# A change to a kernel

A Trainium2 kernel in raw Bass. Each change is traced through the code before it is run; then its result is given, and at the end why.

## The inputs

From the reference program:

~~~python
D_MODEL = 1024
BATCH = 1
SEQ = 256
DEPTH = 2
CHUNK = 64
MEM_LEN = 256
Q_BLOCK = 128
N_MIXERS = 2
DA_HEADS = 6
DA_HEAD_DIM = 64
DA_WIDTH = DA_HEADS * 2 * DA_HEAD_DIM
HG_HEADS = 6
HG_KEY_DIM = 128
HG_VAL_DIM = 128
HG_KEY_WIDTH = HG_HEADS * HG_KEY_DIM
HG_VAL_WIDTH = HG_HEADS * HG_VAL_DIM
MEM_HEADS = 4
MEM_HEAD_DIM = 64
MEM_WIDTH = MEM_HEADS * MEM_HEAD_DIM
MIX_WIDTH = DA_WIDTH + MEM_WIDTH
D_FF_DENSE = 2816
N_EXPERTS = 8
TOP_K = 2
D_FF_EXPERT = 3584
EPS = 1e-6
MASK_VALUE = -1e30
N_A = (DEPTH + 1) // 2
N_B = DEPTH // 2
F32 = jnp.float32
RET_HEADS = 4
RET_DK = 256
RET_DV = 512
RET_CHUNK = 128
MLA_HEADS = 8
MLA_NOPE = 128
MLA_ROPE = 64
MLA_V = 128
MLA_Q_RANK = 256
MLA_KV_RANK = 256
ATTN_Q_BLOCK = 128
MOBA_HEADS = 16
MOBA_DH = D_MODEL // MOBA_HEADS
MOBA_BLOCK = 256
MOBA_TOPK = 3
MOBA_Q_CHUNK = 32
ROPE_THETA = 10000.0
LN_EPS = 1e-5
RMS_EPS = 1e-6
NEG = -1e30
DN_ALPHA = (2.0 * DEPTH) ** 0.25
DN_BETA = (8.0 * DEPTH) ** -0.25
N_ODD = DEPTH // 2
def setup_inputs(seed=0):
    out = dict(first_inputs(seed))
    for name, value in second_inputs(seed + 1).items():
        if name != "x":
            out[name + "_2"] = value
    for name, value in third_inputs(seed + 2).items():
        if name != "x":
            out[name + "_3"] = value
    return out
def setup_inputs(seed=0):
    import zlib
    import numpy as np
    out = dict(_drawn_inputs(seed))
    spreads = {}
    factors = {'a_mem_norm': 8.0,
     'b_out_norm': 3.324,
     'b_mem_norm': 8.0,
     'q_norm_even_2': 8.0,
     'kv_norm_even_2': 8.0,
     'norm_post_3': 2.958,
     'mlstm_conv_b_3': 2.692}
    for name, (base, spread) in spreads.items():
        noise = np.random.default_rng([zlib.crc32(name.encode()), seed]).standard_normal(out[name].shape)
        drawn = base * np.exp(spread * noise) if base else spread * noise
        out[name] = __import__('jax').numpy.asarray(drawn.astype(out[name].dtype))
    for name, factor in factors.items():
        out[name] = (out[name] * factor).astype(out[name].dtype)
    return out
~~~

## The kernel

This version passes the check below. Parts that the changes do not touch are left out, as marked.

~~~python
from contextlib import ExitStack, contextmanager
import numpy as np
import concourse.bass as bass
from concourse import mybir
F32 = mybir.dt.float32
F32R = mybir.dt.float32r
I32 = mybir.dt.int32
U32 = mybir.dt.uint32
ACT = mybir.ActivationFunctionType
ALU = mybir.AluOpType
AX_X = mybir.AxisListType.X
ds = bass.ds
P = 128
S = 256
TT = S // P
D = 1024
DC = D // P
SLOTS = 3
SLOT = 4096
# ... lines 20 to 42 left out
    sums, masks = [np.where(j > tt, 1.0, 0.0)], []
# ... lines 44 to 66 left out
    end = np.arange(n_cmp) * 16 + 31
# ... lines 68 to 72 left out
    rows, at = [], {}
    def add(key, name, offset, n):
        at[key] = sum(r[2] for r in rows)
# ... lines 76 to 92 left out
COLUMN_ROWS, COL = column_table()
# ... lines 94 to 96 left out
class Order:
    def __init__(self, eng, sem):
        self.eng, self.sem, self.n = eng, sem, 0
    def __call__(self, instruction):
        instruction.then_inc(self.sem, 1)
        self.n += 1
        self.eng.wait_ge(self.sem, self.n)
class Stage:
    def __init__(self, nc, block, stack, sems):
        self.nc, self.block, self.stack, self.sems, self.n = nc, block, stack, sems, 0
    def sem(self, name):
        s = self.stack.enter_context(self.nc.semaphore(name, num=self.sems[self.n]))
        self.n += 1
        return s
@contextmanager
def stage(k, name):
    nc = k.nc
    with ExitStack() as stack:
        with nc.Block(no_gpsimd_drain=True) as block:
            if k.used_sems:
                @block.gpsimd
                def _(pool):
                    pool.sem_clear(k.used_sems)
            sems = STAGE_SEMS[k.stages % 2]
            st = Stage(nc, block, stack, sems)
            st.name = name
            yield st
        k.stages += 1
        k.used_sems = range(sems[0], sems[0] + st.n) if st.n else None
# ... lines 126 to 139 left out
    r.acc, r.n, r.tiles, r.rows, r.loads, r.bias = acc, n, tiles, rows, loads or whole, bias
# ... lines 141 to 168 left out
        self.jobs = []
# ... lines 170 to 173 left out
        self.at = 0
# ... lines 175 to 189 left out
    def place(self, r, i, j):
        m, per = Fields(), r.per_turn
        m.r, m.j, m.i = r, j, i
        m.p = i * per + j
        m.number = i * per + (r.first + j)
        m.slot = (r.first + j) % SLOTS
        m.uses = i * (per // SLOTS) + (r.first + j) // SLOTS
        m.landed = 32 * (m.uses + 1 - r.elsewhere)
        group = r.group + j // r.acc
        m.bank, m.before = group % SLOTS, i + group // SLOTS
        m.halves = i * (per * r.parts) + (r.halves + j * r.parts)
        m.pairs = i * (per * (r.parts == 2)) + (r.pairs + j * (r.parts == 2))
        m.buffer = (r.halves + j * r.parts) % 2
        m.parts_before, m.panels_before = (r.parts, m.number - 1) if j or nonzero(i) else r.split_before
        return m
# ... lines 205 to 225 left out
        end = min(nxt + SLOTS, len(self.flat))
# ... lines 227 to 273 left out
    def each_with_next(self, eng, runs, prepare, body, side, evict_first=False):
# ... lines 275 to 358 left out
    def stage(self, name, side=None, extra=(), source=(), features=None, norm=False, heads=None,
              first_turns=0, last_turns=0, spare="six"):
        k, nc, runs = self.k, self.k.nc, self.jobs[self.at]
# ... lines 362 to 402 left out
            def _(sp):
                for dst, src in extra:
                    sp.dma_start(dst, src).then_inc(extra_loaded, 16)
                self.ahead(sp)
                if extra:
                    sp.wait_ge(extra_loaded, 16 * len(extra))
                for step in steps.get("sp", ()):
                    step()
# ... lines 411 to 440 left out
            def _(act):
                self.each_with_next(act, runs, lambda m, halves=(0, 1): self.round_weights(act, m, halves),
                                    lambda m: evict(act, m, "act"), steps.get("act", {}))
            @st.block.vector
            def _(dve):
                self.each_with_next(dve, runs, lambda m, halves=(0, 1): self.rest_of_weights(dve, m, halves),
                                    lambda m: evict(dve, m, "dve"), steps.get("dve", {}), evict_first=norm)
            if "pool" in steps:
                @st.block.gpsimd
                def _(pool):
                    for step in steps["pool"]:
                        step()
        self.at += 1
def turn_identity(k, n, bank):
    for _ in range(n):
        k.nc.tensor.transpose(k.ps[:, bank, 0:P], k.ident[:, :], k.ident[:, :])
# ... lines 457 to 491 left out
        at = x[:, :, ds(p * 512, 512)]
# ... lines 493 to 498 left out
def features_of(k, st, banks, x, out, gain=None, shift=None):
    nc = k.nc
    turned, high_ready, split = st.sem("turned"), st.sem("high_ready"), st.sem("features_split")
# ... lines 502 to 549 left out
def layer_scales(k, st, halves, w_gain, w_bias, moments=True):
# ... lines 551 to 583 left out
    first, last_ = halves[0] + 2, halves[1] + 2
# ... lines 585 to 591 left out
    bank = k.stream.place(run_, 0, halves[1]).bank
# ... lines 593 to 617 left out
def scales_of(k, st, eps=1e-6):
# ... lines 619 to 692 left out
        root_ready, scaled = st.sem("root_ready"), st.sem("scaled")
        transposed, dve_order = st.sem("transposed"), st.sem("dve_order")
# ... lines 695 to 703 left out
            def _(pool):
                nc.gpsimd.memset(zeros, 0.0).then_inc(zeroed, 1)
                pool.wait_ge(zeroed, 1)
# ... lines 707 to 754 left out
        def _(pe):
            if gain is not None:
                pe.wait_ge(scaled, TT)
            for c in range(DC):
                for t in range(TT):
                    last = nc.tensor.transpose(k.ps[:, c // 2, (c % 2) * S + t * P:(c % 2) * S + (t + 1) * P],
                                               y[:, t, c * P:(c + 1) * P], k.ident[:, :])
                if c % 2:
                    last.then_inc(transposed, 1)
def feature_norm(k, name, x, heads, per, out, tmp, eps, pieces, center=False, gain=None, one_gain=None, shift=None,
                 gate=None):
# ... lines 766 to 769 left out
        root_ready, dve_order, scaled = st.sem("root_ready"), st.sem("dve_order"), st.sem("scaled")
# ... lines 771 to 872 left out
def head_steps(k, st, parts, gain, tmp, gate=None):
# ... lines 874 to 898 left out
    def sums():
# ... lines 900 to 953 left out
def unit(scores, values, scale=1.0, mask=None, causal=False, n=S, factor=None, floor=False):
    u = Fields()
    u.scores, u.values, u.scale, u.mask, u.n, u.factor, u.floor = scores, values, scale, mask, n, factor, floor
# ... lines 957 to 962 left out
def attention(k, name, groups, work, last_turns=0, scaled=True):
# ... lines 964 to 973 left out
    with stage(k, name) as st:
        scores_ready, neg_max_ready, exp_done = st.sem("scores_ready"), st.sem("neg_max_ready"), st.sem("exp_done")
        norms_ready, transposed, pt_ready = st.sem("norms_ready"), st.sem("transposed"), st.sem("pt_ready")
        values_done, out_read, dve_order = st.sem("values_done"), st.sem("out_read"), st.sem("dve_order")
# ... lines 978 to 980 left out
        def _(pe):
            for s in range(n_units + 3):
# ... lines 983 to 991 left out
                if 2 <= s <= n_units + 1:
# ... lines 993 to 999 left out
                    for b, rows, first_token, to in u.blocks:
                        for t, at, n in sorted(u.tiles):
                            if t * P < first_token:
                                continue
                            turned = k.ps[0:rows, 2 + m % 2, to + t * P - first_token:to + (t + 1) * P - first_token]
# ... lines 1005 to 1094 left out
        def _(act):
            for s in range(n_units + 4):
                if s < n_units:
# ... lines 1098 to 1103 left out
                    for t, at, n in u.tiles:
                        last = nc.scalar.activation(exps[:, s % 4, at:at + n], scores_of(s)[:, at:at + n], ACT.Exp,
                                                    bias=k.soft[:, s % 2, t:1 + t], scale=u.scale,
# ... lines 1107 to 1151 left out
def modulation_sums(k, st, w, v):
    nc = k.nc
    loaded = [nc.alloc_semaphore(f"ada_loaded{i}") for i in range(3)]
    used, order = st.sem("ada_used"), st.sem("ada_order")
    rows = w["w_ada_3"].rearrange("(k p) c -> p k c", p=P)
    def request(i):
        g, q = divmod(i, 4)
        if i >= 3:
            nc.gpsimd.wait_ge(used, i - 2)
        nc.gpsimd.dma_start(v.ada_parts[i % 3],
                            rows[:, 2 * q:2 * q + 2, g * 512:(g + 1) * 512]).then_inc(loaded[i % 3], 16)
    def add(i):
        g, q = divmod(i, 4)
        total, part = v.ada_sums[:, g, :], v.ada_parts[i % 3]
        nc.vector.wait_ge(loaded[i % 3], 16 * (i // 3 + 1))
        for j in range(2):
            factor = k.c_cols[:, 2 * q + j:2 * q + j + 1]
            if q == 0 and j == 0:
                last = nc.vector.tensor_scalar(total, part[:, j, :], factor, None, ALU.mult)
            else:
                last = nc.vector.scalar_tensor_tensor(total, part[:, j, :], factor, total, ALU.mult, ALU.add)
            if j == 0:
                last.then_inc(order, 1)
# ... lines 1175 to 1181 stand in the diff
    gu, per = r.gu, r.per_turn
    assert r.experts == 1 or (per % SLOTS == 0 and gu % 2 == 0)
# ... lines 1184 to 1191 left out
    def with_next(e, prepare, panel):
        last = isinstance(e, int) and e == r.experts - 1
        for c in range(per):
            if c + 1 < per or not last:
                prepare(stream.place(r, e, c + 1))
            else:
                stream.first_of_next(prepare)
            panel(c)
    with stage(k, name) as st:
# ... lines 1201 to 1207 stand in the diff
        @st.block.sync
        def _(sp):
            for dst, src in extra:
                sp.dma_start(dst, src).then_inc(extra_loaded, 16)
            stream.ahead(sp)
            if extra:
                sp.wait_ge(extra_loaded, 16 * len(extra))
        if beside:
            @st.block.gpsimd
            def _(pool):
                for i in range(24):
                    request(i)
        @st.block.tensor
        def _(pe):
            for c in range(DC):
                turn(c)
            def expert(e):
                for c in range(per):
                    m = stream.place(r, e, c)
                    for h in range(2):
# ... lines 1228 to 1243 left out
                        else:
# ... lines 1245 to 1248 left out
                            for f in range(rows):
                                for t in range(TT):
                                    for i, (src, w) in enumerate(passes):
                                        last = nc.tensor.matmul(k.ps[:, 4 + 2 * t + h, :],
                                                                src[:, f0 + f, t * P:(t + 1) * P], w[:, f, :],
                                                                start=(f0 + f == 0 and i == 0),
# ... lines 1255 to 1261 stand in the diff
                def panel(c):
                    if c < gu:
# ... lines 1264 to 1278 left out
        def _(dve):
            def expert(e):
                def panel(c):
                    if c < gu:
# ... lines 1283 to 1291 left out
                        nc.vector.tensor_tensor(tile(hidden[1]), raw[:, c % 2, :], tile(hidden[0]).bitcast(F32),
                                                ALU.subtract).then_inc(hidden_ready, 1)
# ... lines 1294 to 1296 left out
                for c in range(per):
                    if c + 1 < per:
                        stream.rest_of_weights(dve, stream.place(r, e, c + 1))
# ... lines 1300 to 1306 left out
            for c in range(DC):
                low(c)
            stream.open_stage(lambda m, halves: stream.rest_of_weights(dve, m, halves))
            expert(0)
            stream.first_of_next(lambda m, halves: stream.rest_of_weights(dve, m, halves))
            scales()
    stream.at += 1
EXPERTS, GATE_PANELS, DOWN_PANELS = 8, 14, 7
PANELS = GATE_PANELS + DOWN_PANELS
RANK_TILES = [2 if S * 2 // (r + 1) > P else 1 for r in range(EXPERTS)]
# ... lines 1317 to 1363 left out
    both = pair("picked_both", 14336, 16)[:, :, 0:TURNED_ROOM]
    v.turned = (both[:, 0:DC, :], both[:, DC:2 * DC, :])
# ... lines 1366 to 1386 left out
    v.chosen, v.place, v.at, v.share = (a(20864 + 16 * i, 2, 8) for i in range(4))
    v.counts, v.ranks, v.order_f = (a(20928 + 8 * i, 1, 8)[:, 0, :] for i in range(3))
def routed_experts(k, v, x, final_gain):
    nc, stream = k.nc, k.stream
    r = stream.jobs[stream.at][0]
    first = stream.place(r, 0, 0)
# ... lines 1393 to 1428 left out
    def turns(e, c):
        return (e - (e > TURNED_RANK)) * GATE_PANELS + c
# ... lines 1431 to 1451 left out
    def buffer_free(eng, g, h):
        before = used_before(g, h)
        if g == 0:
            eng.wait_ge(k.panel_used, r.first)
        elif before and before[1] == 0:
            eng.wait_ge(k.first_half_used, r.pairs + before[0] + 1)
        elif before:
            eng.wait_ge(k.panel_used, r.first + before[0] + 1)
# ... lines 1460 to 1473 left out
    with stage(k, "experts") as st:
        dve_order, exp_ready, exps_done = st.sem("dve_order"), st.sem("exp_ready"), st.sem("exps_done")
# ... lines 1476 to 1479 left out
        turned, slots_ready = st.sem("turned"), st.sem("slots_ready")
        silu_ready, product_ready = st.sem("silu_ready"), st.sem("product_ready")
        transposed, hidden_high, hidden_ready = st.sem("transposed"), st.sem("hidden_high"), st.sem("hidden_ready")
        y_high, y_ready, returned, added = st.sem("y_high"), st.sem("y_ready"), st.sem("returned"), st.sem("added")
# ... lines 1484 to 1503 left out
        def _(sp):
            sp.wait_ge(order_ready, 1)
            numbers = {}
            for g, (e, c) in enumerate(order):
# ... lines 1508 to 1515 left out
                for h in range(2):
                    cols = slice(h * (SLOT // 2), (h + 1) * (SLOT // 2))
                    if g >= SLOTS:
                        sp.wait_ge(k.lo_ready, r.halves + 2 * (g - SLOTS) + h + 1)
                    sp.dma_start(k.ring[:, m.slot, cols].unsqueeze(1),
                                 src[:, :, cols]).then_inc(half_loaded[m.slot][h], 16)
# ... lines 1522 to 1753 left out
        def _(act):
# ... lines 1755 to 1916 left out
            nc.scalar.activation(k.stat[:, 2:4], k.stat[:, 0:2], ACT.Sqrt, scale=1.0 / D,
                                 bias=k.eps(1e-6)).then_inc(root_ready, 1)
        @st.block.vector
        def _(dve):
# ... lines 1921 to 1945 left out
            def pick(e):
                n = room(e)
                hi, lo = (v.eighth_picked[:, :, 0:n], v.eighth_picked[:, :, n:2 * n]) if eighth(e) else picked(e)
                for i, (d0, d1) in enumerate(fills(e)):
                    dve.wait_ge(picked_high, fills_before(e) + i + 1)
                    nc.vector.tensor_tensor(lo[:, d0:d1, :],
                                            k.ps[:, fill_bank(e, i), 0:(d1 - d0) * n].rearrange("p (c n) -> p c n", n=n),
                                            hi[:, d0:d1, :].bitcast(F32), ALU.subtract).then_inc(picked_ready, 1)
            def sums(e, c):
# ... lines 1955 to 1971 left out
            def hidden_parts(e, c):
                n = tiles(e)
                dve.wait_ge(hidden_high, (e - WHOLE_RANKS) * GATE_PANELS + c + 1)
                if turned_rank(e):
# ... lines 1976 to 1978 left out
                    nc.vector.tensor_tensor(rest, v.products[c % 2][:, :, P:TURNED_ROOM],
                                            hi[:, :, P:TURNED_ROOM].bitcast(F32), ALU.subtract).then_inc(hidden_ready, 1)
                    return
                nc.vector.tensor_tensor(v.hidden[n][1][:, 2 * c:2 * c + 2, :],
                                        k.ps[:, 3, 0:2 * n * P].rearrange("p (c n) -> p c n", c=2),
                                        v.hidden[n][0][:, 2 * c:2 * c + 2, :].bitcast(F32),
                                        ALU.subtract).then_inc(hidden_ready, 1)
# ... lines 1986 to 1994 left out
            def add(e):
# ... lines 1996 to 2005 left out
                if e != EIGHTH - 1:
                    last.then_inc(added, 1)
            def down_parts(e, n):
                dve.wait_ge(down_high, e * DOWN_PANELS + n + 1)
                hi, lo = v.down_parts[n % 2]
                nc.vector.tensor_tensor(lo, v.hidden_whole[:, 4 * n:4 * n + 4, :], hi.bitcast(F32),
                                        ALU.subtract).then_inc(down_ready, 1)
# ... lines 2013 to 2022 left out
            def eighth_parts(n):
                dve.wait_ge(eighth_high, n + 1)
                parts = v.eighth_parts[n % 2]
                nc.vector.tensor_tensor(parts[:, :, EIGHTH_ROOM:P], v.eighth_hidden[:, 4 * n:4 * n + 4, :],
                                        parts[:, :, 0:EIGHTH_ROOM].bitcast(F32), ALU.subtract).then_inc(eighth_split, 1)
# ... lines 2028 to 2045 left out
            nc.vector.tensor_copy(w[:, :, 3], w[:, :, 0]).then_inc(exp_ready, 1)
# ... lines 2047 to 2155 left out
        def _(sp):
            for dst, src in pairs:
                sp.dma_start(dst, src).then_inc(loaded, 16)
            sp.wait_ge(loaded, 16 * len(pairs))
LAM_INIT = 0.8 - 0.6 * float(np.exp(-0.3 * 0))
HEADS1 = 6
MEM_HEADS = 4
def plan_block1(k, w):
# ... lines 2164 to 2168 left out
    v.alibi, v.work, v.tmp, v.rows = a(9216, 6, S + P), a(12288, 6), a(13312, 6), a(14848, 5, P)
    v.dense_hidden = (k.pair_part("dense_hidden_hi", 4096, 22), k.pair_part("dense_hidden_lo", 9728, 22))
    v.dense_gated, v.dense_raw = a(15360, 2, 512), a(16384, 2, 512)
    v.q, v.fz, v.i_tok, v.g = a(4096, 6), a(5632, 2, 768), a(7168, 2, 768), a(8704, 6)
    v.log_f, v.kT, v.qm_b = v.fz, a(10240, 6), a(11776, 2)
    v.levels, v.level_masks, v.decays = a(12288, 9, P), a(13440, 8, P), a(14464, 16, P)
    v.qe, v.ke, v.attn, v.cross = a(16512, 14, P), a(18304, 14, P), a(20096, 6, P), a(0, 4, P)
    v.k_tok, v.tmp_b, v.work_b = a(14464, 2, 768), a(16000, 6), a(17536, 6)
    v.ada_parts = [a(2048, 2, 512), a(3072, 2, 512), a(0, 2, 512)]
    v.ada_sums = a(17536, 6, 512)
    plan_routed(k, v)
    v.mem_pairs = [(k.pair_part("mem_a_hi", 4096, 8), k.pair_part("mem_a_lo", 12288, 8)),
                   (k.pair_part("mem_b_hi", 14336, 8), k.pair_part("mem_b_lo", 16384, 8))]
    v.cat_parts = (v.cat, k.pair_part("cat_hi", 4096, 8), k.pair_part("cat_lo", 2048, 8))
    s = k.stream
    runs = []
    for i, m in enumerate("ab"):
        kv = w[f"{m}_w_mem_kv"]
        runs.append(run("FT", kv, 0, v.mem_pairs[i], by_halves(half_features(v.km[i]), half_tokens(v.vm[i])),
                        halves="FT"))
    s.add(runs)
# ... lines 2190 to 2211 left out
def setup(k, w, c, v):
# ... lines 2213 to 2220 left out
    with stage(k, "setup") as st:
# ... lines 2222 to 2226 left out
        def _(sp):
            for t in range(TT):
                sp.dma_start(v.mem_tok[:, t, :], w["mem"][t * P:(t + 1) * P, :]).then_inc(mem_loaded, 16)
            sp.dma_start(k.ident[:, :], c["ident"]).then_inc(ident_loaded, 16)
            k.stream.load_range(sp, 0, 2)
            sp.dma_start(k.x[:, :, :], w["x"].rearrange("(t p) d -> p t d", p=P)).then_inc(k.x_loaded, 16)
            for dst, name in small:
                sp.dma_start(dst[:, :], c[name]).then_inc(k.small_loaded, 16)
            k.stream.load_range(sp, 2, SLOTS)
        @st.block.scalar
        def _(act):
            act.dma_start(k.cols[:, 0:N_COLS], w["columns"]).then_inc(columns_loaded, 16)
            for i, name in enumerate(("a_lam_q1", "a_lam_k1", "a_lam_q2", "a_lam_k2")):
                act.dma_start(lam[:, i, :], w[name].flatten().partition_broadcast(P)).then_inc(k.lam_loaded, 16)
            act.wait_ge(mean_ready, 1)
            nc.scalar.activation(k.stat[:, 4:6], k.stat[:, 2:4], ACT.Sqrt).then_inc(root_ready, 1)
            k.stream.round_weights(act, first_panel, (0,))
        @st.block.tensor
        def _(pe):
            pe.wait_ge(ident_loaded, 16)
            turn_identity(k, 24, 0)
# ... lines 2248 to 2272 left out
def second_memory(k, st, v, steps):
    nc = k.nc
    first = k.stream.place(k.stream.jobs[0][0], 0, 0)
# ... lines 2276 to 2285 left out
    def low():
        for c in range(DC):
            nc.vector.wait_ge(second_high, 2 * (c // 2) + 2)
            nc.vector.scalar_tensor_tensor(low_b[:, c, :], chunk(c), gain(c), high_b[:, c, :].bitcast(F32), ALU.mult,
                                           ALU.subtract).then_inc(second_split, 1)
# ... lines 2291 to 2299 left out
    def lambda_exps():
        nc.scalar.wait_ge(lam_sums, 1)
        nc.scalar.activation(k.small[:, 2:4], k.small[:, 0:2], ACT.Exp).then_inc(lam_exps, 1)
# ... lines 2303 to 2318 left out
def memory_groups(k, qm, km, vm, cat):
    groups = []
    for h in range(MEM_HEADS):
        r = 64 * (h % 2)
        u = unit([(qm[r:r + 64, h // 2, :], km[r:r + 64, h // 2, :])],
# ... lines 2324 to 2372 stand in the diff
    with stage(k, "hgrn_attention") as st:
# ... lines 2374 to 2379 stand in the diff
        def score_bank(m):
            return 2 + 2 * (m % 2)
        @st.block.tensor
        def _(pe):
            def exponents(m):
# ... lines 2385 to 2387 left out
                for b in range(2):
                    last = nc.tensor.matmul(k.ps[:, b, :], v.log_f[:, t, h * P:(h + 1) * P],
# ... lines 2390 to 2404 left out
            for m in range(n):
# ... lines 2406 to 2410 left out
                for lv in range(7):
                    nc.tensor.matmul(k.ps[:, first + lv // 4, (lv % 4) * P:(lv % 4 + 1) * P], halves(m, v.ke)[:, lv, :],
                                     halves(m, v.qe)[:, lv, :], start=True, stop=True)
                last = nc.tensor.matmul(k.ps[:, first + 1, 3 * P:4 * P], v.kT[:, h, t * P:(t + 1) * P],
                                        v.q[:, h, t * P:(t + 1) * P], start=True, stop=True)
                if t:
                    cross = v.cross[:, (h % 2) * 2:(h % 2) * 2 + 2, :]
                    last = nc.tensor.matmul(k.ps[:, 6, 0:P], cross[:, 0, :], cross[:, 1, :], start=True, stop=True)
                last.then_inc(scores_done, 1)
                if m + 2 < n:
# ... lines 2421 to 2427 stand in the diff
            def copy_out(h):
                act.wait_ge(out_ready, h + 1)
                nc.scalar.activation(v.cat[:, h, :], k.ps[:, 7, (h % 2) * S:(h % 2 + 1) * S], ACT.Copy).then_inc(out_read, 1)
            for m in range(n):
                act.wait_ge(sums_ready, m + 1)
                if m >= 2:
                    act.wait_ge(decayed, m - 1)
                nc.scalar.activation(v.decays[:, (m % 2) * 8:(m % 2) * 8 + 8, :].rearrange("p l t -> p (l t)"),
                                     k.ps[:, 0:2, :].rearrange("p b n -> p (b n)"),
                                     ACT.Exp).then_inc(exp_done, 1)
                if m % 2 and m > 2:
                    copy_out((m - 3) // 2)
            copy_out(HEADS1 - 1)
        @st.block.vector
        def _(dve):
            o = Order(dve, dve_order)
            def decay(m):
# ... lines 2445 to 2453 left out
                cross = v.cross[:, (h % 2) * 2:(h % 2) * 2 + 2, :]
                if t == 0:
                    nc.vector.tensor_tensor(cross[:, 0:1, :], e[:, 0:1, :], k1, ALU.mult).then_inc(decayed, 1)
                else:
                    nc.vector.tensor_tensor(cross[:, 1:2, :], e[:, 7:8, :], q1, ALU.mult).then_inc(decayed, 1)
            def mask(m):
# ... lines 2460 to 2464 left out
                o(nc.vector.tensor_tensor(scores, scores, v.level_masks.rearrange("p l t -> p (l t)"), ALU.mult))
                a = v.attn[:, (h % 2) * 3:(h % 2) * 3 + 3, :]
# ... lines 2467 to 2470 left out
            decay(0)
            for m in range(n):
# ... lines 2473 to 2478 stand in the diff
                             (k.c_cols[:, 0:8], w["c_3"].flatten().rearrange("(k p) -> p k", p=P))],
            features=(v.mem_tok, v.mem_pairs[0], lambda i: column(k, "a_mem_norm", i)),
            side=lambda st: second_memory(k, st, v, input_scales(k, st)))
    s.stage("in_a", features=(k.x, k.h, lambda i: column(k, "a_norm_mix", i)))
    groups = []
    for h in range(HEADS1):
# ... lines 2485 to 2492 left out
    s.stage("out_a", heads=lambda st: head_steps(k, st, v.cat_parts, column(k, "a_subln"), v.tmp), side=lambda st: residual_scales(k, st), norm=True, last_turns=36, spare="unused")
    swiglu(k, "dense", k.x, k.h, v.dense_hidden, v.dense_gated, v.dense_raw,
# ... lines 2495 to 2502 stand in the diff
            extra=[(v.gain_row, w["moe_norm"].partition_broadcast(P))])
    s.stage("router", features=(k.x, k.h, lambda i: column(k, "moe_norm", i)),
            side=lambda st: router_steps(k, st, v, k.x, v.gain_row), extra=[(v.slot_numbers, c["slots"])])
    routed_experts(k, v, k.x, w["final_norm"].flatten().partition_broadcast(P))
RET_HEADS, RET_DV = 4, 512
# ... lines 2508 to 2522 left out
    v.angle, v.turned, v.cos, v.sin = a(12288, 3), k.xn.rearrange("p t (c n) -> p (t c) n", n=S)[:, 0:4, :], a(18432, 3), a(19200, 3)
# ... lines 2524 to 2545 left out
    scale = (MLA_NOPE + MLA_ROPE) ** -0.5
# ... lines 2547 to 2566 left out
def rotation_tables(k, st, w, v):
# ... lines 2568 to 2579 left out
    def request():
# ... lines 2581 to 2587 left out
    def turns():
        o(nc.vector.tensor_scalar(cos, angle, 1.0 / two_pi, None, ALU.mult))
        o(nc.vector.tensor_scalar(cos, cos, magic, None, ALU.add))
        o(nc.vector.tensor_scalar(cos, cos, magic, None, ALU.subtract))
    def remainders():
        for part in (c1, c2, c3):
# ... lines 2594 to 2605 left out
def rotation(k, st, pieces, partner, cos, sin, turned, first, tables_ready=None):
    nc = k.nc
    j = cos.shape[1]
    runs = k.stream.jobs[k.stream.at]
    flat = [(r, p) for r in runs for p in range(r.count)]
    turned_ready, turned_used, rotated = st.sem("turned_ready"), st.sem("turned_used"), st.sem("rotated")
    def turn(i):
        x, panel = pieces[i]
        if panel is not None:
            m = k.stream.place(flat[panel][0], 0, flat[panel][1])
            nc.tensor.wait_ge(k.group_read[m.bank], m.before + 1)
# ... lines 2617 to 2622 left out
    def rotate_(i):
# ... lines 2624 to 2635 left out
        nc.vector.tensor_tensor(grouped(turned[:, 0:n, :]), grouped(banks), tabled(sin), ALU.mult).then_inc(turned_used, 1)
# ... lines 2637 to 2639 left out
        nc.vector.tensor_tensor(x, x, turned[:, 0:n, :], ALU.add).then_inc(rotated, 1)
# ... lines 2641 to 2650 left out
def latent_norm(k, st, v):
# ... lines 2652 to 2654 left out
    ones, root = k.diag[:, 0, :], k.norm_row[:, 0:512]
    halves = v.mq_mkv.rearrange("p (h g) n -> p h g n", h=2)
    def prepare():
        nc.vector.tensor_scalar(ones, k.ones[:, :], 1.0 / (2 * P), None, ALU.mult).then_inc(ones_ready, 1)
    def squares():
        nc.scalar.activation(v.qm_squares, v.mq_mkv, ACT.Square).then_inc(squared, 1)
    def sums():
# ... lines 2662 to 2668 left out
    def roots():
        nc.scalar.wait_ge(sums_ready, 1)
        nc.scalar.activation(root, k.ps[:, 6, :], ACT.Sqrt, bias=k.eps(1e-6)).then_inc(root_ready, 1)
# ... lines 2672 to 2683 left out
def retention_norm(k, st, v, latent_root_ready):
# ... lines 2685 to 2687 left out
    order, scaled = st.sem("order"), st.sem("scaled")
# ... lines 2689 to 2694 left out
    def prepare():
        nc.vector.tensor_scalar(k.ones_n[:, :], k.ones[:, :], 1.0 / (4 * P), None, ALU.mult).then_inc(ones_ready, 1)
    def total(y, bank):
# ... lines 2698 to 2700 left out
    def sums(h):
# ... lines 2702 to 2705 left out
        total(head(v.cat, h), 7).then_inc(sums_ready, 1)
    def centre(h):
        nc.vector.wait_ge(sums_ready, h + 1)
        nc.vector.tensor_tensor(head(v.cat, h), head(v.cat, h), spread(k.ps[:, 7, 0:S]), ALU.subtract).then_inc(centred, 1)
# ... lines 2710 to 2735 left out
def mla_steps(k, st, v):
    first = 2
    end = first + RET_HEADS + 1
    lat_prepare, lat_squares, lat_sums, lat_roots, lat_finish, lat_ready, lat_root_ready = latent_norm(k, st, v)
    prepare, sums, centre, squares, square_sums, roots, finish, root_ready = retention_norm(k, st, v, lat_root_ready)
    turns = rotation(k, st, [(v.kpe, None), (v.qpe, 4)], k.half_rot, v.cos[:, 2:3, :], v.sin[:, 2:3, :],
# ... lines 2742 to 2795 left out
        def _(dve):
            for h in range(RET_HEADS):
                dve.wait_ge(scores_ready, h + 1)
                if h >= 2:
                    dve.wait_ge(out_ready, h - 1)
                nc.vector.tensor_tensor(v.weights[:, 2 * (h % 2):2 * (h % 2) + 2, :],
                                        k.ps[:, h % 2, :].rearrange("p (b n) -> p b n", b=2),
                                        v.decay[:, 2 * h:2 * h + 2, :], ALU.mult).then_inc(decayed, 1)
        @st.block.scalar
        def _(act):
            for h in range(RET_HEADS):
                act.wait_ge(out_ready, h + 1)
                nc.scalar.activation(v.cat[:, 4 * h:4 * h + 4, :].rearrange("p c n -> p (c n)"),
                                     k.ps[:, 4 + 2 * (h % 2):6 + 2 * (h % 2), :].rearrange("p b n -> p (b n)"),
                                     ACT.Copy).then_inc(out_read, 1)
def block2(k, w, c, v, extra=()):
# ... lines 2812 to 2823 left out
    s.stage("out_even", source=v.cat_parts, first_turns=26, last_turns=72,
            side=lambda st: layer_scales(k, st, (2, 5), w["ln_g_2"][0], w["ln_b_2"][0])[0])
# ... lines 2826 to 2847 left out
    v.decays, v.sqk, v.probs_t = v.ya, a(11840, 8), a(13936, 8)
# ... lines 2849 to 2912 left out
    steps, at = {}, 0
# ... lines 2914 to 2918 left out
def causal_conv(k, st, x_pad, out, taps, key, work, rounds, counts, bias=None, ready=None):
    n = out.shape[1]
    engine, sems = k.nc.vector, {}
# ... lines 2922 to 2925 left out
    for c, _, t1 in work:
# ... lines 2927 to 2956 left out
    act_order, dve_order = st.sem("act_order"), st.sem("dve_order")
    act_in_turn, dve_in_turn = Order(nc.scalar, act_order), Order(nc.vector, dve_order)
    gates = k.stream.place(k.stream.jobs[k.stream.at][1], 0, 0)
    def logs():
        nc.scalar.wait_ge(k.group_read[gates.bank], gates.before + 1)
        t1 = th(f.pos)
        act_in_turn(nc.scalar.activation(t1, f.f_gate, ACT.Abs))
        act_in_turn(nc.scalar.activation(t1, t1, ACT.Exp, scale=-1.0))
        nc.scalar.activation(t1, t1, ACT.Ln, bias=1.0).then_inc(logs_ready, 1)
# ... lines 2966 to 3005 left out
        dve_order, scores_ready, probs_ready = st.sem("dve_order"), st.sem("scores_ready"), st.sem("probs_ready")
# ... lines 3007 to 3009 left out
        def _(act):
            nc.scalar.activation(neg_stab, neg_stab, ACT.Exp)
            for h in range(LSTM_HEADS):
                for i in range(2 * h, 2 * h + 2):
                    last = nc.scalar.activation(v.decays[:, i, :], v.decays[:, i, :], ACT.Exp, bias=neg_m[:, i:i + 1])
                last.then_inc(exp_done, 1)
            for s in range(LSTM_HEADS + 1):
                if s < LSTM_HEADS:
                    act.wait_ge(transposed, s + 1)
                    nc.scalar.activation(two(v.probs_t, s), k.ps[:, s, :], ACT.Copy).then_inc(pt_ready, 1)
                if s >= 1:
                    act.wait_ge(out_ready, s)
                    nc.scalar.activation(two(v.ya, s - 1), k.ps[:, 3 + s, :], ACT.Copy)
# ... lines 3023 to 3049 left out
        def _(dve):
            o = Order(dve, dve_order)
            for h in range(LSTM_HEADS):
                dve.wait_ge(scores_ready, h + 1)
                dve.wait_ge(exp_done, h + 1)
                at = slice(2 * h, 2 * h + 2)
                o(nc.vector.scalar_tensor_tensor(two(v.sqk, h), k.ps[:, 4 + h, :], 1.0 / 16, two(v.decays, h),
                                                 ALU.mult, ALU.mult))
                o(nc.vector.tensor_reduce(den[:, at], v.sqk[:, at, :], AX_X, ALU.add))
                o(nc.vector.tensor_scalar(pos[:, at], den[:, at], -1.0, None, ALU.mult))
                o(nc.vector.tensor_tensor(den[:, at], den[:, at], pos[:, at], ALU.max))
                o(nc.vector.tensor_tensor(den[:, at], den[:, at], neg_stab[:, at], ALU.max))
                o(nc.vector.reciprocal(den[:, at], den[:, at]))
                nc.vector.tensor_tensor(v.sqk[:, at, :], v.sqk[:, at, :], den[:, at].unsqueeze(2).broadcast_to([P, 2, S]),
                                        ALU.mult).then_inc(probs_ready, 1)
            nc.vector.tensor_tensor(v.ao, v.ao, v.az, ALU.mult)
def qk_conv(k, st, v):
    nc, stream = k.nc, k.stream
    first, second = stream.jobs[stream.at][0], stream.jobs[stream.at][2]
# ... lines 3069 to 3084 left out
    for engine, more in decay_steps(k, st, v).items():
# ... lines 3086 to 3088 left out
def conformer_conv(k, st, v, u_pad, work, counts, ready=None):
# ... lines 3090 to 3092 left out
def wide_norm(k, st, x, heads, per, out, tmp, gain, gate, shift=None, eps=1e-5):
# ... lines 3094 to 3096 left out
    inverted, scaled = st.sem("inverted"), st.sem("scaled")
    silu_ready = st.sem("silu_ready") if shift else None
    cols = heads * S
    first = 6 if cols > 512 else 7
# ... lines 3101 to 3123 left out
    n.sums = sums
# ... lines 3125 to 3138 left out
        nc.scalar.activation(root, all_of(first), ACT.Sqrt, bias=k.eps(eps)).then_inc(root_ready, 1)
# ... lines 3140 to 3147 left out
    n.scale = scale
# ... lines 3149 to 3166 left out
    nc, stream = k.nc, k.stream
# ... lines 3168 to 3175 left out
        at = slice(4 * p, 4 * p + 4)
# ... lines 3177 to 3189 left out
    runs = k.stream.jobs[k.stream.at]
    keys, gates = k.stream.place(runs[1], 0, 0), k.stream.place(runs[4], 0, 0)
# ... lines 3192 to 3222 left out
        ready, turned, hidden_ready = st.sem("ready"), st.sem("turned"), st.sem("hidden_ready")
        @st.block.tensor
        def _(pe):
            n = 2 * N_CMP
            for c in range(4):
                last = nc.tensor.transpose(k.ps[:, 2, c * n:(c + 1) * n], v.hidden_tok[0:n, 0, c * P:(c + 1) * P],
                                           k.ident[0:n, 0:n])
            last.then_inc(turned, 1)
            pe.wait_ge(hidden_ready, 1)
            for c in range(2):
                last = nc.tensor.matmul(k.ps[:, 0, 0:2 * N_CMP], v.w2[:, c, :], v.hidden[:, c, :], start=(c == 0),
                                        stop=(c == 1))
            last.then_inc(ready, 1)
            for g in range(NSA_GROUPS):
                for c in range(2):
                    last = nc.tensor.matmul(k.ps[0:N_CMP, 1, g * P:(g + 1) * P],
                                            v.hidden[:, 2 + c, g * N_CMP:(g + 1) * N_CMP], v.w2[:, 2 + c, :],
                                            start=(c == 0), stop=(c == 1))
            last.then_inc(ready, 1)
        @st.block.vector
        def _(dve):
            dve.wait_ge(turned, 1)
            nc.vector.tensor_copy(v.hidden.rearrange("p c n -> p (c n)"),
                                  k.ps[:, 2, 0:8 * N_CMP]).then_inc(hidden_ready, 1)
            dve.wait_ge(ready, 1)
            nc.vector.tensor_copy(v.kc[:, 0, :], k.ps[:, 0, 0:2 * N_CMP])
            dve.wait_ge(ready, 2)
            nc.vector.tensor_copy(v.vc[0:N_CMP, :, :].rearrange("p g n -> p (g n)"), k.ps[0:N_CMP, 1, 0:2 * P])
def merge_steps(k, st, v):
    nc = k.nc
    added = st.sem("added")
# ... lines 3254 to 3300 left out
        at = slice(half * 512, (half + 1) * 512)
# ... lines 3302 to 3345 left out
        for i, (keys, vals) in enumerate(((v.ks, v.vs), (v.kw, v.vw))):
# ... lines 3347 to 3362 left out
    k.x, k.xn = sb("x_tokens", [P, TT, D])[:, :, :], sb("xn", [P, TT, D])[:, :, :]
# ... lines 3364 to 3372 left out
    k.ident, k.ones, k.upper = sb("ident", [P, P]), sb("ones", [P, P]), sb("upper", [P, P])
# ... lines 3374 to 3376 left out
    k.cols, k.rows = sb("cols", [P, 640]), k.xn
# ... lines 3378 to 3387 left out
    k.c_cols, k.lstm = sb("c_cols", [P, 32]), sb("lstm", [P, 56])
    k.i_f, k.g3 = sb("i_f", [P, TT, 8])[:, :, :], sb("g3", [P, TT, 24])[:, :, :]
    k.ps = nc.alloc_psum_tensor("ps", [P, 8, 512], F32)
    k.stages, k.used_sems = 0, None
    k.panel_used = nc.alloc_semaphore("panel_used")
# ... lines 3393 to 3395 left out
    k.group_read = [nc.alloc_semaphore(f"group_read{i}") for i in range(SLOTS)]
    k.stream = Stream(k)
# ... lines 3398 to 3401 left out
        k.stream = Stream(k)
# ... lines 3403 to 3439 left out
    columns = [laid_out(name, inputs[name]).reshape(-1)[at:at + n * P].reshape(n, P).T for name, at, n in COLUMN_ROWS]
    arrays["in_columns"] = np.ascontiguousarray(np.concatenate(columns, 1))
    w["columns"] = nc.dram_tensor("in_columns", arrays["in_columns"].shape, F32, kind="ExternalInput").ap()
# ... lines 3443 to 3449 left out
~~~

## The check

Each version is built for the chip and then run in the instruction-level simulator with its race detector on. The run must end, and the outputs must be finite and agree with the reference within bounds. A version can fail by a data race, a semaphore race, a deadlock, NaN or inf, wrong values, a read of memory that it has not written, or a refusal by the build. The simulator fills memory that was never written with NaN and refuses most reads of bytes that still belong to an earlier tile. The race detector takes semaphore waits and drains, with what follows from them, as order. Queue order serves between TensorE's matmuls and transposes, except in the row-tile case below; on another engine it does not order a compute instruction's write after an earlier compute instruction's read, whatever the distance. It also counts as data races, when nothing orders them, two engines on one PSUM bank and 32-partition quadrant, reads included; two matmuls from different row tiles of one tiling mode into one bank and quadrant; and two Pool instructions in which different Q7 cores both read or both write the same 16 partitions, the cores being counted from each operand's start partition. A wait on an engine's compute instruction covers its earlier compute instructions. Most reads of SBUF or PSUM bytes last written under another tensor's name are refused, padding included.

## Change 1, to the kernel above

~~~diff
--- before.py
+++ after.py
@@ -1175,7 +1175,17 @@
                 nc.vector.wait_ge(order, i + 1)
         last.then_inc(used, 1)
         nc.vector.wait_ge(used, i + 1)
-    return request, add
+    def column_sums(pe, added):
+        pe.wait_ge(added, 24)
+        modulation_columns(k, v, 6, 0, ADA_EARLY)
+    return request, add, used, column_sums
+ADA_EARLY = 19
+def modulation_columns(k, v, bank, first, end):
+    sums = v.ada_sums.rearrange("p g n -> p (g n)")
+    for i in range(first, end):
+        last = k.nc.tensor.matmul(k.ps[:, bank, i - first:i - first + 1], sums[:, i * P:(i + 1) * P], k.ones[:, 0:1],
+                                  start=True, stop=True)
+    return last
 def swiglu(k, name, x, h_in, hidden, gated, raw, weight=None, extra=(), beside=None, features=None):
     nc, stream = k.nc, k.stream
     r = stream.jobs[stream.at][0]
@@ -1201,7 +1211,7 @@
         silu_ready, product_ready, hidden_ready = st.sem("silu_ready"), st.sem("product_ready"), st.sem("hidden_ready")
         hidden_high_ready = st.sem("hidden_high_ready")
         extra_loaded = st.sem("extra_loaded") if extra else None
-        request, add = beside(st) if beside else (None, None)
+        request, add, modulated, column_sums = beside(st) if beside else (None, None, None, None)
         turn, high, low, features_split = features_of(k, st, (4, 5, 6, 7), *features)
         squares, first_half, roots, scales = scales_of(k, st)
         x_added = st.sem("x_added")
@@ -1255,7 +1265,10 @@
                                                                 stop=(f0 + f == r.tiles - 1 and i == 2))
                         last.then_inc(k.first_half_used if h == 0 else k.panel_used, 1)
             over_experts(pe, expert)
-            turn_identity(k, 58, 3)
+            if beside:
+                column_sums(pe, modulated)
+            else:
+                turn_identity(k, 58, 3)
         @st.block.scalar
         def _(act):
             def expert(e):
@@ -2324,49 +2337,55 @@
                  lambda b, h=h: vm[:, b, h * 64:(h + 1) * 64])
         groups.append(([u], r, 64, cat[r:r + 64, 6 + h // 2, :], None))
     return groups
-def hgrn_gates(k, v):
-    nc = k.nc
-    with stage(k, "hgrn_gates") as st:
-        act_order, log_ready, keys_ready = st.sem("act_order"), st.sem("log_ready"), st.sem("keys_ready")
-        transposed, dve_order = st.sem("transposed"), st.sem("dve_order")
-        ada_summed, ada_order = st.sem("ada_summed"), st.sem("ada_order")
-        ada, ada_sums = k.c_cols[:, 8:32], v.ada_sums.rearrange("p g n -> p (g n)")
-        t1 = v.tmp_b.rearrange("p c n -> p (c n)")
-        fz = v.fz.rearrange("p t n -> p (t n)")
-        @st.block.scalar
-        def _(act):
-            o = Order(act, act_order)
-            nc.scalar.activation(v.k_tok.rearrange("p t n -> p (t n)"), fz, ACT.Sigmoid,
-                                 scale=-1.0).then_inc(keys_ready, 1)
-            o(nc.scalar.activation(t1, fz, ACT.Abs))
-            o(nc.scalar.activation(t1, t1, ACT.Exp, scale=-1.0))
-            nc.scalar.activation(t1, t1, ACT.Ln, bias=1.0).then_inc(log_ready, 1)
-        @st.block.tensor
-        def _(pe):
-            for i in range(24):
-                last = nc.tensor.matmul(k.ps[:, 6, i:i + 1], ada_sums[:, i * P:(i + 1) * P], k.ones[:, 0:1],
-                                        start=True, stop=True)
-            last.then_inc(ada_summed, 1)
-            pe.wait_ge(keys_ready, 1)
-            for h in range(HEADS1):
-                for t in range(TT):
-                    last = nc.tensor.transpose(k.ps[:, h // 2, (h % 2) * S + t * P:(h % 2) * S + (t + 1) * P],
-                                               v.k_tok[:, t, h * P:(h + 1) * P], k.ident[:, :])
-            last.then_inc(transposed, 1)
-            turn_identity(k, 30, 7)
-        @st.block.vector
-        def _(dve):
-            o = Order(dve, ada_order)
-            dve.wait_ge(ada_summed, 1)
-            o(nc.vector.tensor_tensor(ada, k.ps[:, 6, 0:24], k.cols[:, COL["shift"]:COL["shift"] + 24], ALU.add))
-            nc.vector.scalar_tensor_tensor(ada[:, 8:16], ada[:, 8:16], 1.0,
-                                           k.cols[:, COL["norm_pre_3"]:COL["norm_pre_3"] + 8], ALU.add, ALU.mult)
-            dve.wait_ge(transposed, 1)
-            nc.vector.tensor_copy(v.kT.rearrange("p c n -> p (c n)"),
-                                  k.ps[:, 0:3, :].rearrange("p b n -> p (b n)"))
-            dve.wait_ge(log_ready, 1)
-            nc.vector.scalar_tensor_tensor(v.log_f.rearrange("p t n -> p (t n)"), fz, 0.0, t1, ALU.min,
-                                           ALU.subtract)
+def gate_steps(k, st, v):
+    nc, stream = k.nc, k.stream
+    runs = stream.jobs[stream.at]
+    sigmoid_ready, absolute, exp_ready, log_ready = (st.sem(n) for n in ("keys_ready", "absolute", "exp_ready", "log_ready"))
+    turned, copied, scaled = st.sem("keys_turned"), st.sem("keys_copied"), st.sem("ada_scaled")
+    ada = k.c_cols[:, 8:8 + ADA_EARLY]
+    t1 = v.tmp_b.rearrange("p c n -> p (c n)")
+    fz = v.fz.rearrange("p t n -> p (t n)")
+    k_tok = v.k_tok.rearrange("p t n -> p (t n)")
+    def key_chunk(h):
+        return k.ps[:, 6 + (h % 4) // 2, (h % 2) * S:(h % 2 + 1) * S]
+    def sigmoids():
+        for r in runs[1:3]:
+            m = stream.place(r, 0, 0)
+            nc.scalar.wait_ge(k.group_read[m.bank], m.before + 1)
+        nc.scalar.activation(k_tok, fz, ACT.Sigmoid, scale=-1.0).then_inc(sigmoid_ready, 1)
+        nc.scalar.activation(t1, fz, ACT.Abs).then_inc(absolute, 1)
+    def logs():
+        nc.scalar.wait_ge(absolute, 1)
+        nc.scalar.activation(t1, t1, ACT.Exp, scale=-1.0).then_inc(exp_ready, 1)
+        nc.scalar.wait_ge(exp_ready, 1)
+        nc.scalar.activation(t1, t1, ACT.Ln, bias=1.0).then_inc(log_ready, 1)
+    def turns(heads):
+        nc.tensor.wait_ge(sigmoid_ready, 1)
+        if heads[0]:
+            nc.tensor.wait_ge(copied, 1)
+        else:
+            nc.tensor.wait_ge(scaled, 2)
+        for h in heads:
+            for t in range(TT):
+                last = nc.tensor.transpose(key_chunk(h)[:, t * P:(t + 1) * P], v.k_tok[:, t, h * P:(h + 1) * P],
+                                           k.ident[:, :])
+        last.then_inc(turned, 1)
+    def modulation():
+        nc.vector.tensor_tensor(ada, k.ps[:, 6, 0:ADA_EARLY], k.cols[:, COL["shift"]:COL["shift"] + ADA_EARLY],
+                                ALU.add).then_inc(scaled, 1)
+        nc.vector.wait_ge(scaled, 1)
+        nc.vector.scalar_tensor_tensor(ada[:, 8:16], ada[:, 8:16], 1.0,
+                                       k.cols[:, COL["norm_pre_3"]:COL["norm_pre_3"] + 8], ALU.add,
+                                       ALU.mult).then_inc(scaled, 1)
+    def keys(first, n):
+        nc.vector.wait_ge(turned, 2 if first else 1)
+        nc.vector.tensor_copy(v.kT[:, first:first + n, :].rearrange("p c n -> p (c n)"),
+                              k.ps[:, 6:6 + n // 2, :].rearrange("p b n -> p (b n)")).then_inc(copied, 1)
+    def decays():
+        nc.vector.wait_ge(log_ready, 1)
+        nc.vector.scalar_tensor_tensor(v.log_f.rearrange("p t n -> p (t n)"), fz, 0.0, t1, ALU.min, ALU.subtract)
+    return {"act": {4: [sigmoids], 5: [logs]}, "pe": {5: [lambda: turns(range(4))], 6: [lambda: turns(range(4, 6))]},
+            "dve": {2: [modulation], 5: [lambda: keys(0, 4)], 6: [decays, lambda: keys(4, 2)]}}
 def hgrn_attention(k, v):
     nc = k.nc
     n = HEADS1 * TT
@@ -2374,6 +2393,7 @@
         sums_ready, exp_done, decayed = st.sem("sums_ready"), st.sem("exp_done"), st.sem("decayed")
         scores_done, attn_ready = st.sem("scores_done"), st.sem("attn_ready")
         out_ready, out_read, dve_order = st.sem("out_ready"), st.sem("out_read"), st.sem("dve_order")
+        ada_summed = st.sem("ada_summed")
         levels = v.levels.rearrange("p l t -> p (l t)")
         def halves(m, x):
             return x[:, (m % 2) * 7:(m % 2) * 7 + 7, :]
@@ -2421,7 +2441,8 @@
                     exponents(m + 2)
                 if t == 0 and h:
                     outputs(h - 1)
-            turn_identity(k, 22, 0)
+            modulation_columns(k, v, 0, ADA_EARLY, 24).then_inc(ada_summed, 1)
+            turn_identity(k, 8, 1)
             outputs(HEADS1 - 1)
         @st.block.scalar
         def _(act):
@@ -2473,6 +2494,9 @@
                 if m + 1 < n:
                     decay(m + 1)
                 mask(m)
+            dve.wait_ge(ada_summed, 1)
+            nc.vector.tensor_tensor(k.c_cols[:, 8 + ADA_EARLY:32], k.ps[:, 0, 0:24 - ADA_EARLY],
+                                    k.cols[:, COL["shift"] + ADA_EARLY:COL["shift"] + 24], ALU.add)
 def block1(k, w, c, v):
     nc, s = k.nc, k.stream
     s.stage("mem_kv", extra=[(v.alibi.rearrange("p c n -> p (c n)"), c["alibi"]),
@@ -2495,8 +2519,8 @@
            beside=lambda st: modulation_sums(k, st, w, v),
            features=(k.x, k.h, lambda i: column(k, "dense_norm", i)))
     s.stage("in_b", features=(k.x, k.h, lambda i: column(k, "b_norm_mix", i)), extra=[(v.levels.rearrange("p c n -> p (c n)"), c["levels"]),
-                           (v.level_masks.rearrange("p c n -> p (c n)"), c["level_masks"])])
-    hgrn_gates(k, v)
+                           (v.level_masks.rearrange("p c n -> p (c n)"), c["level_masks"])],
+            side=lambda st: gate_steps(k, st, v))
     hgrn_attention(k, v)
     attention(k, "memory_attention_b", memory_groups(k, v.qm_b, v.km[1], v.vm[1], v.cat), v.work_b)
     s.stage("out_b", heads=lambda st: head_steps(k, st, v.cat_parts, column(k, "b_out_norm"), v.tmp_b, v.g), side=lambda st: residual_scales(k, st), norm=True, last_turns=34, spare="unused",
~~~

### Trace

1. Hunks in order.
 - (a) `modulation_sums` also returns `used` and `column_sums`. New `modulation_columns` issues matmuls from `v.ada_sums` into a bank. `ADA_EARLY = 19`.
 - (b) `swiglu` unpacks four values.
 - (c) The PE tail in `swiglu` becomes `column_sums` into bank 6 when `beside` is set; otherwise it stays `turn_identity(k, 58, 3)`.
 - (d) `hgrn_gates` is removed. `gate_steps` replaces it, with seven semaphores, banks 6 and 7, `k_tok`, `tmp_b`, `fz`, `kT` and `c_cols[8:27]`.
 - (e) `hgrn_attention` gains `ada_summed`, columns 19 to 23 into bank 0, `turn_identity(k, 8, 1)`, and a DVE add into `c_cols[27:32]`.
 - (f) `in_b` gets a `side`, and the call to `hgrn_gates` goes.

2. Operand shapes of `modulation_columns`. `sums[:, i*P:(i+1)*P]` is [128,128] and `k.ones[:, 0:1]` is [128,1]; the output is [128,1] in PSUM. That is the removed code's matmul with another column base. For bank 6 the output columns are 0..18; for bank 0 they are 0..4. Both are legal, and each has `start=True`, `stop=True`. A later start clears written-bits in the bank but not data, by the Trainium skill's page on PSUM, so earlier columns survive.

3. Does `pe.wait_ge(added, 24)` get met? Each `add(i)` increments `used` once, and `request` runs i = 0..23. With 24 adds the value ends at 24. The calls to `add` are in left-out DVE lines; the request count agrees with 24. `modulated` is `used`, raised by a DVE compute instruction in each add, and a wait on an engine's compute instruction covers its earlier compute instructions, so all the sums are complete when PE passes this wait.

4. Is bank 6 free at the tail of `swiglu`? The down matmuls target `k.ps[:, 4 + 2 * t + h, :]`, so t=1, h=0 is bank 6, which holds result columns 0..511 of the second token tile. `column_sums` then writes columns 0..18 of that bank. Its only wait is on `added`, which counts DVE additions and not the reads of the down result. Whether the 24th addition follows the read of bank 6 depends on left-out lines. This stays open and would also be an ordering matter.

5. `gate_steps` memory. `k_tok` is `a(14464, 2, 768)`, 14464..16000. `tmp_b` is 16000..17536. `level_masks` ends at 13440+1024 = 14464. `kT` is 10240..11776. None meets the other, nor `ada_sums` at 17536. The in-place `fz`/`log_f` write waits for `log_ready`, which follows every ACT read of `fz`.

6. `gate_steps` semaphores. PE `turns(0..3)` waits `sigmoid_ready` 1 and `scaled` 2, so `modulation` has read bank 6 first. DVE `keys(0, 4)` waits `turned` 1 and copies banks 6 and 7, raising `copied` to 1. PE `turns(4, 5)` waits `copied` 1 and rewrites bank 6. DVE `keys(4, 2)` waits `turned` 2. ACT waits `absolute` 1 and `exp_ready` 1 before each dependent step. No cycle shows: DVE `modulation` is at step 2, before any need of PE's step 5. Whether the features of `in_b` touch bank 6 before `modulation` reads it is in left-out lines.

7. Late columns in `hgrn_attention`: are the sums still there? `ada_sums = a(17536, 6, 512)` covers 17536..20608. `ke = a(18304, 14, P)` covers 18304..20096, and `attn = a(20096, 6, P)` covers 20096..20864. The source of column i starts at 17536 + 128·i.
 - Column 19: 19968..20096, which is `ke[:, 13, :]`.
 - Column 20: 20096, `attn[:, 0, :]`.
 - Columns 21 and 22: `attn` 1 and 2.
 - Column 23: 20480..20608, `attn[:, 3, :]`.
 The old code formed all 24 columns before `hgrn_attention`, so the overlap did no harm. Now these five are read after the loop over m.

8. Are those bytes rewritten by then? `halves(m, v.ke)` for odd m is slots 7..13, and PE reads `[:, lv, :]` for lv 0..6, so slot 13 holds key factors from m = 1 on. `a = v.attn[:, (h % 2) * 3:(h % 2) * 3 + 3, :]` gives slots 0..2 for even h and 3..5 for odd h. So all five columns take their input from attention data. `c_cols[27:32]` would be finite but wrong as modulation values.

9. Is the read also unordered? The last head is h = 5, m = 10 and 11, with `attn` slots 3..5. DVE order is decay(0), then decay(m+1), mask(m). At m = 11 PE finishes its scores, does `last.then_inc(scores_done, 1)` and goes straight to `modulation_columns(k, v, 0, ADA_EARLY, 24)`. `outputs(HEADS1 - 1)`, the consumer of head 5's `attn`, comes after. `mask(11)` consumes the scores of m = 11, so it cannot have ended before PE issues them. `mask(10)` comes after decay(11) on DVE, so PE's need of decay(11) does not cover it either. The m = 11 score banks are 4 and 5, last used by m = 9, so reuse asks only for mask(9).

10. Which of the two masks writes slot 3 is in left-out lines, but either lands while nothing printed orders column 23's matmul read against it. DVE does not wait for that matmul: `scores_done` was raised earlier, and the only new semaphore, `ada_summed`, is waited after all masks. Thus PE reads 20480..20608 while DVE writes the same bytes with no semaphore in either direction. The overview page of the Trainium skill states that engines run in parallel and synchronise only through semaphores.

11. Bank 0 itself. `exponents(11)` used banks 0 and 1. ACT's Exp of m = 11 read them before decay(11), which the scores of m = 11 need for `ke` and `qe`. So the write to bank 0 is clear. `turn_identity(k, 8, 1)` moves to bank 1, so DVE's read of bank 0 under `ada_summed` has no PE neighbour there, and outputs go to bank 7. The new DVE operands, [128,5] PSUM and [128,5] SBUF, are legal.

12. Weighing. The late columns read overwritten storage on every schedule, which alone would give wrong values. The detector meets the unordered access to `attn[:, 3, :]` inside that same stage, before outputs are compared. Bank 6 at the `swiglu` tail is a further possible conflict of the same kind and earlier. The arena views carry no separate names in the printed calls, so a refusal by name is less likely. The forecast is a data race, with wrong values as the runner-up.

Verdict before the run: it fails with a data race (chance of passing: 4 in 100).

### Result

The version failed with a data race.

~~~text
PsumBankConflict: PSUM bank conflict (core 0): DVE READ(ps) and the earlier PE WRITE(ps) both use PSUM bank 6, partitions 0-31, and nothing orders them: the earlier instruction is PE instruction #2354 and engine DVE is only synchronized with PE instructions through #2344.
Prior Instruction I-3589 :  PE Matmult out=[dt.float32@ps_set+3081:[[4096, 128], [1, 1]]] in=[dt.float32@ones_set:[[128, 128], [1, 1]], dt.float32@arena_set+18688:[[21250, 128], [1, 128]]] start_tensor_calc=True stop_tensor_calc=True tile_size=(128, 128) tile_position=(0, 0) 
Current Instruction I-4024 : DVE TensorTensor wait:S[panel_used]>=26 out=[dt.float32@x_tokens_set:[[2048, 128], [1024, 2], [1, 512]]] in=[dt.float32@x_tokens_set:[[2048, 128], [1024, 2], [1, 512]], dt.float32@ps_set+2048:[[4096, 128], [1024, 2], [1, 512]]] op=AluOpType.add  update:S[x_added]++1
~~~

## Trying a fix

Step 4 left this fault open. The PE write at `ps_set+3081` is bank 6, column 9, from `column_sums`; the DVE read at `ps_set+2048` is the residual add of h = 0, over banks 4 and 6. Its `x_added` increment is the missing wait. Steps 7 to 10 found the late-column slip, mended too.

~~~diff
--- before.py
+++ after.py
@@ -1267,4 +1267,5 @@
             over_experts(pe, expert)
             if beside:
+                pe.wait_ge(x_added, 1)
                 column_sums(pe, modulated)
             else:
@@ -2402,4 +2403,5 @@
         @st.block.tensor
         def _(pe):
+            modulation_columns(k, v, 7, ADA_EARLY, 24).then_inc(ada_summed, 1)
             def exponents(m):
                 h, t = divmod(m, TT)
@@ -2442,5 +2444,4 @@
                 if t == 0 and h:
                     outputs(h - 1)
-            modulation_columns(k, v, 0, ADA_EARLY, 24).then_inc(ada_summed, 1)
             turn_identity(k, 8, 1)
             outputs(HEADS1 - 1)
@@ -2490,4 +2491,7 @@
                 nc.vector.tensor_reduce(a[:, t, :], scores.rearrange("p (l t) -> p t l", l=8), AX_X,
                                         ALU.add).then_inc(attn_ready, 1)
+            dve.wait_ge(ada_summed, 1)
+            nc.vector.tensor_tensor(k.c_cols[:, 8 + ADA_EARLY:32], k.ps[:, 7, 0:24 - ADA_EARLY],
+                                    k.cols[:, COL["shift"] + ADA_EARLY:COL["shift"] + 24], ALU.add)
             decay(0)
             for m in range(n):
@@ -2495,7 +2499,4 @@
                     decay(m + 1)
                 mask(m)
-            dve.wait_ge(ada_summed, 1)
-            nc.vector.tensor_tensor(k.c_cols[:, 8 + ADA_EARLY:32], k.ps[:, 0, 0:24 - ADA_EARLY],
-                                    k.cols[:, COL["shift"] + ADA_EARLY:COL["shift"] + 24], ALU.add)
 def block1(k, w, c, v):
     nc, s = k.nc, k.stream
~~~

PE now writes bank 6 only after the add of h = 0 has read it. The five late columns are formed before DVE writes `ke` or `attn`, and DVE reads them from bank 7 before the first `outputs`. The wait needs one increment, which the message shows. The main risk is that the features of `in_b`, in left-out lines, use bank 6 before `modulation` reads it; that could appear as a second fault. Chance of passing: 58 in 100.

The patched version passed the check.

The pass confirms that `x_added` orders the bank 6 writes after the add of h = 0, a cure with no order to spare; the version was not run on a chip. It gives up the overlap of the early columns with that add, and moves the late columns from the tail of `hgrn_attention` to its head. No run tested that move alone. That bank 7 is read before `outputs` writes it rests on left-out waits. `in_b` raised no fault.

## Why change 1 failed

The deciding rule is the check's: two engines on one PSUM bank and 32-partition quadrant need an order. Before the change the tail wrote bank 3 with `turn_identity(k, 58, 3)`, clear of the down results. For the late columns the rule is that a sum must be read before its bytes are reused; `hgrn_gates` did so. On a chip, columns 0 to 18 can replace down results before they are added, and the Trainium skill's PSUM page says an overlap in time raises `PSUM_COLLISION`, with wrong data for the reader.

The trace in hindsight. A wrong choice of place led the forecast: step 12 says "The detector meets the unordered access to `attn[:, 3, :]`", but the reported pair lies in `swiglu`, an earlier stage. Step 4 had that place, with the correct bank and the single wait, yet left it open on unseen lines; the result settles it.

Steps 7 and 8 recount correctly, but the wrong values they predict were not run. The patched version forms the late columns before `ke` and `attn` are written. Steps 9 and 10 rest on left-out lines of the masks and of PE's waits; that race was not run.

To carry over. When matmuls are added to a stage or moved to another bank, check that their bank holds no result another engine has still to read, or that a wait before them covers that read and not only their inputs.
